# A change to a kernel

A Trainium2 kernel in raw Bass. Each change is traced through the code before it is run; then its result is given, and at the end why.

## The inputs

From the reference program:

~~~python
D_MODEL = 2048
BATCH = 1
SEQ = 512
DEPTH = 1
GRID_W = 64
CTX_LEN = 256
D_MIX = D_MODEL
D_FOURIER = D_MIX // 2
N_FOURIER_GROUPS = 4
FOURIER_GROUP = D_FOURIER // N_FOURIER_GROUPS
D_LRU = D_MIX - D_FOURIER
N_LRU_HEADS = 8
LRU_HEAD = D_LRU // N_LRU_HEADS
LRU_CONV = 4
LRU_C = 8.0
D_FF = 5632
FFN_CONV = 3
N_MOD = 6
EPS = 1e-6
POS_BASE = 10000.0
kernel_name = "hybrid_fourier_rglru_dit_block"
_drawn_inputs = setup_inputs
def setup_inputs(seed: int = 0) -> dict:
    key = jax.random.key(seed)
    ks = jax.random.split(key, 32)
    f32 = jnp.float32
    nrm = lambda k, shape, s: jax.random.normal(k, shape, f32) * s
    u = jax.random.uniform(ks[16], (DEPTH, 2, D_LRU), f32, 0.9, 0.999)
    a_base = u ** (1.0 / LRU_C)
    lam = jnp.log(a_base) - jnp.log1p(-a_base)
    return {
        "x": nrm(ks[0], (BATCH, SEQ, D_MODEL), 1.0),
        "c": nrm(ks[1], (BATCH, D_MODEL), 1.0),
        "ctx": nrm(ks[2], (BATCH, CTX_LEN, D_MODEL), 1.0),
        "c_ctx": nrm(ks[3], (D_MODEL,), 1.0),
        "w_ada": nrm(ks[4], (DEPTH, D_MODEL, N_MOD * D_MODEL), 0.5 * D_MODEL ** -0.5),
        "b_ada": nrm(ks[5], (DEPTH, N_MOD * D_MODEL), 0.01),
        "g_mix_pre": 1.0 + nrm(ks[6], (DEPTH, D_MODEL), 0.02),
        "g_mix_post": 1.0 + nrm(ks[7], (DEPTH, D_MODEL), 0.02),
        "g_ffn_pre": 1.0 + nrm(ks[8], (DEPTH, D_MODEL), 0.02),
        "g_ffn_post": 1.0 + nrm(ks[9], (DEPTH, D_MODEL), 0.02),
        "w_in": nrm(ks[10], (DEPTH, D_MODEL, D_FOURIER + 2 * D_LRU), D_MODEL ** -0.5),
        "conv_lru_w": nrm(ks[11], (DEPTH, LRU_CONV, D_LRU), LRU_CONV ** -0.5),
        "conv_lru_b": nrm(ks[12], (DEPTH, D_LRU), 0.01),
        "w_rec_gate": nrm(ks[13], (DEPTH, 2, N_LRU_HEADS, LRU_HEAD, LRU_HEAD), LRU_HEAD ** -0.5),
        "b_rec_gate": nrm(ks[14], (DEPTH, 2, D_LRU), 0.01),
        "w_in_gate": nrm(ks[15], (DEPTH, 2, N_LRU_HEADS, LRU_HEAD, LRU_HEAD), LRU_HEAD ** -0.5),
        "b_in_gate": nrm(ks[17], (DEPTH, 2, D_LRU), 0.01),
        "lru_lambda": lam,
        "w_fourier": nrm(ks[18], (DEPTH, N_FOURIER_GROUPS, FOURIER_GROUP, FOURIER_GROUP), FOURIER_GROUP ** -0.5),
        "b_fourier": nrm(ks[19], (DEPTH, D_FOURIER), 0.01),
        "w_out": nrm(ks[20], (DEPTH, D_MIX, D_MODEL), D_MIX ** -0.5),
        "w_up": nrm(ks[21], (DEPTH, D_MODEL, 2 * D_FF), D_MODEL ** -0.5),
        "conv_ffn_w": nrm(ks[22], (DEPTH, FFN_CONV, 2 * D_FF), FFN_CONV ** -0.5),
        "conv_ffn_b": nrm(ks[23], (DEPTH, 2 * D_FF), 0.01),
        "w_down": nrm(ks[24], (DEPTH, D_FF, D_MODEL), D_FF ** -0.5),
    }
def setup_inputs(seed=0):
    import zlib
    import numpy as np
    out = dict(_drawn_inputs(seed))
    spreads = {}
    factors = {'ctx': 5.817,
     'b_ada': 4.136,
     'g_mix_pre': 7.998,
     'g_mix_post': 8.0,
     'g_ffn_pre': 24.392,
     'g_ffn_post': 31.977,
     'conv_lru_b': 8.0,
     'b_rec_gate': 64.0,
     'b_in_gate': 64.0,
     'b_fourier': 64.0,
     'conv_ffn_b': 49.079}
    for name, (base, spread) in spreads.items():
        noise = np.random.default_rng([zlib.crc32(name.encode()), seed]).standard_normal(out[name].shape)
        drawn = base * np.exp(spread * noise) if base else spread * noise
        out[name] = __import__('jax').numpy.asarray(drawn.astype(out[name].dtype))
    for name, factor in factors.items():
        out[name] = (out[name] * factor).astype(out[name].dtype)
    return out
~~~

## The kernel

This version passes the check below. Parts that the changes do not touch are left out, as marked.

~~~python
from contextlib import ExitStack, contextmanager
import numpy as np
import concourse.bass as bass
from concourse import mybir
F32 = mybir.dt.float32
F32R = mybir.dt.float32r
ALU = mybir.AluOpType
ACT = mybir.ActivationFunctionType
ds = bass.ds
P = 128
D = 2048
KT = D // P
L = 512
C = 256
GRID = 64
HEADS = 8
GROUPS = 4
GW = 256
FT = 5632 // P
CH = 4
NCH = FT // CH
RING = 4
UNIT = 8 * P
NFREQ = L // 2 + 2
EPS = 1e-6
U_HEADS = 4 * HEADS
U_FOUR = 4 * GROUPS
U_OUT = 2 * KT
U_FFN = 2 * 2 * FT + NCH * KT // 2
UNITS = U_HEADS + U_FOUR + U_OUT + U_FFN
NADA = 4
ASLOTS = 4
ACOL = 256
NBG = (6 * D - NADA * 1024) // ACOL
BGU = KT // 2
LAST_ADA = NBG - 1
PAR = {}
NPAR = 0
for _name, _n in (("ones", P), ("ident", P), ("cond", 2 * KT), ("b_ada", 6 * KT), ("g_mix_pre", KT), ("g_mix_post", KT),
                  ("g_ffn_pre", KT), ("g_ffn_post", KT), ("lam", 2 * HEADS), ("b_fourier", 8), ("lru_conv_w", 4 * HEADS),
                  ("lru_conv_b", HEADS), ("gate_b", 4 * HEADS)):
    PAR[_name] = (NPAR, _n)
    NPAR += _n
LATE = {}
NPOS = NLATE = 0
for _name, _n in (("row_pos", 8 * (L // GRID)), ("col_pos", 8 * GRID), ("ffn_conv_w", 3 * 2 * FT), ("ffn_conv_b", 2 * FT)):
    LATE[_name] = (NLATE, _n)
    NLATE += _n
    if _name == "col_pos":
        NPOS = NLATE
class Chain:
    def __init__(self, eng, sem):
        self.eng, self.sem, self.base, self.k = eng, sem, 0, 0
    def step(self, ins):
        ins.then_inc(self.sem, 1)
        self.k += 1
    def wait(self):
        self.eng.wait_ge(self.sem, self.base + self.k)
    @contextmanager
    def loop(self, start, stop, per):
        first = self.base + self.k
        with self.eng.Fori(start, stop) as i:
            self.base, self.k = (i - start) * per + first, 0
            yield i
            assert self.k == per, (self.k, per)
        self.base, self.k = first + (stop - start) * per, 0
def build(nc, x_t, ctx_t, par_d, late_d, stream, ada0, adabg, gates_d, tabs_d, out_t):
    ctx = ExitStack()
    with ctx:
        def sem(name):
            return ctx.enter_context(nc.semaphore(name))
        def sbuf(stack, name, shape, dt=F32, side=None):
            return stack.enter_context(nc.sbuf_tensor(name, shape, dt, side=side))
# ... lines 74 to 85 left out
        def pcol(name, a=0, n=None):
            at, width = PAR[name]
            return par[:, ds(at + a, width if n is None else n)]
        def lcol(t, name, a=0, n=None):
            at, width = LATE[name]
            return t[:, ds(at + a, width if n is None else n)]
        def tile(t, k, a=0, b=L):
            return t[:, ds(k * L + a, b - a)]
# ... lines 94 to 100 left out
            sq0 = sbuf(s, "sq0", [P, 2, L])
            ss_x = sbuf(s, "ss_x", [P, L])
            ss_c = sbuf(s, "ss_c", [P, C])
            pos0 = sbuf(s, "pos0", [P, NPOS])
            ada_rows = sbuf(s, "ada_rows", [P, 512])
        mix = ExitStack()
        ada_raw = sbuf(mix, "ada_raw", [P, ASLOTS, 2 * ACOL], side="right")
        ada_acc = sbuf(mix, "ada_acc", [P, ACOL], side="right")
        with ExitStack() as late:
            y_lru = sbuf(late, "y_lru", [P, HEADS * L], side="right")
            with ExitStack() as s:
                sbuf(s, "hc_hi_kept", [P, KT, C])
                sbuf(s, "hc_lo_kept", [P, KT, C])
                xc = sbuf(s, "xc", [P, C + L])
# ... lines 115 to 156 left out
        bank = [ctx.enter_context(nc.psum_tensor(f"bank{i}", [P, 512], F32)) for i in range(8)]
# ... lines 158 to 160 left out
        hi_done, lo_done = sem("hi_done"), sem("lo_done")
# ... lines 162 to 164 left out
        ada_eaten, ada_summed, ada_read = sem("ada_eaten"), sem("ada_summed"), sem("ada_read")
# ... lines 166 to 175 left out
        tab_in, tab_hi, tab_lo = sem("tab_in"), sem("tab_hi"), sem("tab_lo")
        uf_done, uf_copied, eo_done, eo_rounded, eo_split = (
            sem(n) for n in ("uf_done", "uf_copied", "eo_done", "eo_rounded", "eo_split"))
        m_done, m_rounded, m_split = sem("m_done"), sem("m_rounded"), sem("m_split")
        nyq_done, nyq_read = sem("nyq_done"), sem("nyq_read")
        p_done, p_rounded, p_split = sem("p_done"), sem("p_rounded"), sem("p_split")
        yf_done, yf_read = sem("yf_done"), sem("yf_read")
# ... lines 183 to 189 left out
        ffn_round, ffn_split = sem("ffn_round"), sem("ffn_split")
        down_done, down_added = sem("down_done"), sem("down_added")
# ... lines 192 to 200 left out
        GATE_BANKS = ((3, 5), (6, 1))
        POOL_SUM = [k for k in range(KT) if k % 3 != 2]
        POOL_H2 = [k for k in range(KT) if k % 3 == 2]
        def shared(sems, pool_tiles, k):
            mine = k in pool_tiles
            return sems[mine], sum((j in pool_tiles) == mine for j in range(k + 1))
        R_FOUR = U_HEADS // RING
        R_OUT = R_FOUR + U_FOUR // RING
        R_FFN = R_OUT + U_OUT // RING
        ROUNDS = UNITS // RING
        ADA_ROUNDS = NADA * KT // RING
        @block.sync
        def _(sp):
            def load_unit(rnd, s):
                if isinstance(rnd, int) and rnd == 0:
                    sp.wait_ge(ada0_used, NADA * KT - RING + s + 1)
                else:
                    sp.wait_ge(lo_done, rnd * RING + s - 3)
                sp.dma_start(w_raw[:, s, :], stream[rnd * RING + s]).then_inc(raw_in[s], 16)
            def load_ada(chunk, q):
                if not (isinstance(chunk, int) and chunk == 0 and q < ASLOTS):
                    sp.wait_ge(ada_eaten, chunk * BGU + q - ASLOTS + 1)
                sp.dma_start(ada_raw[:, q % ASLOTS, :], adabg[chunk * BGU + q]).then_inc(ada_in[q % ASLOTS], 16)
            def load_ada0(r):
                for s in range(RING):
                    if not isinstance(r, int) or r > 0:
                        sp.wait_ge(ada0_used, r * RING + s - 3)
                    sp.dma_start(w_raw[:, s, :], ada0[r * RING + s]).then_inc(raw_in[s], 16)
            sp.dma_start(par[:, :], par_d).then_inc(par_in, 16)
            load_ada0(0)
# ... lines 231 to 255 left out
            for n in range(4):
                sp.dma_start(y_four[:, ds(n * 2 * NFREQ, 2 * NFREQ)], tabs_d[n]).then_inc(tab_in, 16)
            sp.dma_start(wf_raw[:, :], tabs_d[4, :, 0:2 * GW]).then_inc(tab_in, 16)
            for s in range(RING):
                load_unit(R_FOUR + 1, s)
            def four_loads(g):
                if not isinstance(g, int):
                    sp.wait_ge(tab_lo, g + 4)
                    sp.dma_start(wf_raw[:, :], tabs_d[g + 4, :, 0:2 * GW]).then_inc(tab_in, 16)
                for s in range(RING):
                    load_unit(g + R_FOUR + 2, s)
                    for q in range(4):
                        load_ada(g * 2 + HEADS + 1 + s // 2, 4 * (s % 2) + q)
            four_loads(0)
            with sp.Fori(1, GROUPS) as g:
                four_loads(g)
            sp.wait_ge(yc_ready, KT)
            def out_loads(i, chunks):
                for s in range(RING):
                    load_unit(i + R_OUT + 2, s)
                    for q in range(2 * chunks):
                        load_ada(i * 2 + HEADS + 2 * GROUPS + 1 + s * chunks // 4, 2 * chunks * s % BGU + q)
            for i in range(3):
                out_loads(i, 2)
                for j in ((0,), (1,), (2, 3))[i]:
                    sp.dma_start(x1[:, 4 * j:4 * j + 4, :], x_t[:, 4 * j:4 * j + 4, :]).then_inc(x_in[j], 16)
            sp.dma_start(late_par[:, :], late_d).then_inc(late_in, 16)
            with sp.Fori(3, KT // 2 - 1) as i:
                out_loads(i, 2)
            out_loads(KT // 2 - 1, 1)
            with sp.Fori(R_FFN + 2, ROUNDS) as r:
                for s in range(RING):
                    load_unit(r, s)
            for k in range(KT):
                sp.wait_ge(*shared(out_ready, POOL_SUM, k))
                sp.dma_start(out_t[:, k, :], x1[:, k, :]).then_inc(stored, 16)
            sp.wait_ge(stored, 16 * KT)
        @block.gpsimd
        def _(pool):
            def remainders(r):
                for s in range(RING):
                    pool.wait_ge(hi_done, r * RING + s + 1)
                    nc.gpsimd.tensor_tensor(w_lo[:, s, :], w_raw[:, s, :], w_hi[:, s, :].bitcast(F32),
                                            ALU.subtract).then_inc(lo_done, 1)
            with pool.Fori(0, R_OUT + 5) as r:
                remainders(r)
# ... lines 302 to 310 left out
            for n in range(len(POOL_H2) + 1):
                if n < len(POOL_H2):
                    k = POOL_H2[n]
                    nc.gpsimd.tensor_tensor(tile(acc, k), x1[:, k, :], ss1[:, :], ALU.mult).then_inc(h2_pre[1], 1)
                if n > 0:
                    k = POOL_H2[n - 1]
# ... lines 317 to 325 left out
        def _(act):
            chain = Chain(act, act_chain)
            sq_n = [0]
            def round_unit(rnd, s):
                act.wait_ge(raw_in[s], rnd * 16 + 16 * (ADA_ROUNDS + 1))
                nc.scalar.activation(w_hi[:, s, :], w_raw[:, s, :], ACT.Copy).then_inc(hi_done, 1)
            def square(dst, src, n):
                if not (isinstance(n, int) and n < 2):
                    act.wait_ge(sq_added, n - 1)
                nc.scalar.activation(dst, src, ACT.Square).then_inc(sq_done, 1)
            def std(n, rms):
                act.wait_ge(var_done, n + 1)
                nc.scalar.activation(rms, rms, ACT.Sqrt).then_inc(std_done, 1)
# ... lines 339 to 343 left out
            def copy_rows(c, half):
                act.wait_ge(ada0_used, 16 * c + 8 * half + 8)
                if c + half > 0:
                    act.wait_ge(turned, 2 * c + half)
                nc.scalar.activation(ada_rows[0:2, :], bank[half][0:2, :], ACT.Copy).then_inc(rows_copied, 1)
# ... lines 349 to 422 left out
            def round_table(n, dst, src):
                act.wait_ge(tab_in, 80 if isinstance(n, int) else n * 16 + 16)
                nc.scalar.activation(dst, src[:, 0:dst.shape[-1]], ACT.Copy).then_inc(tab_hi, 1)
            def fourier_input(g, t):
                n = g * 2 + t
                act.wait_ge(uf_done, n + 1)
                round_unit(g + R_FOUR + 1, 2 * t)
                round_unit(g + R_FOUR + 1, 2 * t + 1)
                if isinstance(g, int) and t == 0:
                    act.wait_ge(head_done, HEADS)
                else:
                    act.wait_ge(eo_split, n)
                nc.scalar.activation(u_sb[:, :], bank[t][:, :], ACT.Copy).then_inc(uf_copied, 1)
                act.wait_ge(eo_done, n + 1)
                if not (isinstance(g, int) and g == 0):
                    act.wait_ge(p_done, g)
                nc.scalar.activation(nyq[:, t, 0:1], u_sb[:, C:C + 1], ACT.Copy)
                nc.scalar.activation(eo_hi[:, t, :, :], eo[:, :, :], ACT.Copy).then_inc(eo_rounded, 1)
            def round_m(g):
                act.wait_ge(m_done, g + 1)
                for t in range(2):
                    nc.scalar.activation(m_hi[:, t, :], bank[6 + t][:, :], ACT.Copy).then_inc(m_rounded, 1)
            def round_p(g):
                act.wait_ge(p_done, g + 1)
                for t in range(2):
                    nc.scalar.activation(p_hi[:, t, :], bank[4 + t][:, :], ACT.Copy).then_inc(p_rounded, 1)
            def round_ycat(n, src):
                nc.scalar.activation(h_hi[:, n, :], src, ACT.Copy).then_inc(yc_rounded, 1)
# ... lines 451 to 500 left out
            def seed(f, src, dst, tile, done):
                nc.scalar.activation(dst, src, ACT.Identity, bias=lcol(late_par, "ffn_conv_b", tile, 1),
                                     scale=lcol(late_par, "ffn_conv_w", tile * 3 + 1, 1)).then_inc(done, 1)
            def round_act(q):
                nc.scalar.activation(act_hi[:, q, :], cg[:, q % 2, :], ACT.Copy).then_inc(ffn_round, 1)
            def pair(c, p, rnd):
                n = c * CH + p
                act.wait_ge(up_g, n + 1)
                round_unit(rnd, 0)
                round_unit(rnd, 1)
                if not (isinstance(c, int) and p == 0):
                    act.wait_ge(ffn_prod, n)
                    if p > 0 and not isinstance(c, int):
                        act.wait_ge(down_done, c * KT)
                    round_act((p - 1) % CH)
                if not (isinstance(c, int) and p < 2):
                    act.wait_ge(ffn_split, n - 1)
                seed(n, bank[2 * (p % 2)][:, :], cg[:, p % 2, :], n, seed_g)
                act.wait_ge(up_v, n + 1)
                round_unit(rnd, 2)
                round_unit(rnd, 3)
                seed(n, bank[2 * (p % 2) + 1][:, :], cv[:, :], n + FT, seed_v)
                act.wait_ge(conv_g, n + 1)
                nc.scalar.activation(cg[:, p % 2, :], cg[:, p % 2, :], ACT.Gelu_apprx_tanh).then_inc(ffn_gelu, 1)
            for p in range(CH):
                pair(0, p, R_FFN + p + 1)
            with act.Fori(1, NCH) as c:
                r0 = c * 6 + R_FFN - 2
                pair(c, 0, r0 + 1)
                for j in range(4):
                    act.wait_ge(down_done, c * KT + 4 * j + 4 - KT)
                    round_unit(r0 + 2 + j // 2, 2 * (j % 2))
                    round_unit(r0 + 2 + j // 2, 2 * (j % 2) + 1)
                for p in range(1, CH):
                    pair(c, p, r0 + 3 + p)
            act.wait_ge(ffn_prod, FT)
            round_act(CH - 1)
            act.wait_ge(ffn_split, FT)
            act.wait_ge(down_done, (NCH - 1) * KT + 4)
            round_unit(ROUNDS - 1, 0)
            round_unit(ROUNDS - 1, 1)
            act.wait_ge(down_done, (NCH - 1) * KT + 8)
            round_unit(ROUNDS - 1, 2)
            round_unit(ROUNDS - 1, 3)
            for m in range(KT):
                act.wait_ge(down_added, (NCH - 1) * KT + m + 1)
                square(cg[:, m % 2, :], tile(acc, m), m + 3 * KT)
            std(4, ss2[:, :])
        @block.tensor
        def _(pe):
            def three(out, w, w_l, v, v_l, start, stop):
                nc.tensor.matmul(out, w, v, start=start, stop=False)
                nc.tensor.matmul(out, w, v_l, start=False, stop=False)
                return nc.tensor.matmul(out, w_l, v, start=False, stop=stop)
            def unit(s, j):
                return w_hi[:, s, P * j:P * j + P], w_lo[:, s, P * j:P * j + P]
            def token_totals(ss, b):
                nc.tensor.matmul(b[:, 0:ss.shape[-1]], ones, ss, start=True, stop=True).then_inc(totals, 1)
            def ada_half(c, half):
                for q in range(8):
                    s = q % RING
                    pe.wait_ge(raw_in[s], c * 64 + 32 * half + 16 * (q // RING) + 16)
                    for i in range(2):
                        k = 2 * q + i
                        mm = nc.tensor.matmul(bank[half][0:2, :], csil[:, 2 * k:2 * k + 2], w_raw[:, s, 512 * i:512 * i + 512],
                                              start=k == 0, stop=k == KT - 1)
                    mm.then_inc(ada0_used, 1)
            def turn(c, half):
                pe.wait_ge(rows_copied, c * 2 + half + 1)
                if half == 0 and not (isinstance(c, int) and c == 0):
                    pe.wait_ge(mod_made, c)
                for j in range(4):
                    mm = nc.tensor.matmul(bank[5][:, 8 * half + 2 * j:8 * half + 2 * j + 2], ada_rows[0:2, P * j:P * j + P],
                                          ident[0:2, 0:2], start=True, stop=True)
                mm.then_inc(turned, 1)
            pe.wait_ge(csil_done, 1)
            ada_half(0, 0)
# ... lines 578 to 592 left out
            turn(NADA - 1, 1)
            def half_job(out, rnd, s, half, ready=None):
                pe.wait_ge(lo_done, rnd * RING + s + half + 1)
                for j in range(8):
                    k = 8 * half + j
                    if ready is not None:
                        pe.wait_ge(*ready(k))
                    w, w_l = unit(s + half, j)
                    mm = three(out, w, w_l, h_hi[:, k, :], h_lo[:, k, :], k == 0, k == KT - 1)
                return mm
            def job(out, rnd, s, ready=None):
                for half in range(2):
                    mm = half_job(out, rnd, s, half, ready)
                return mm
            def sum_ada(n, b):
                pe.wait_ge(ada_eaten, n * BGU + BGU)
                for j in range(2):
                    mm = nc.tensor.matmul(b[:, j:j + 1], ada_acc[:, P * j:P * j + P], ones[:, 0:1], start=True, stop=True)
                mm.then_inc(ada_summed, 1)
            def head(h):
                first = isinstance(h, int)
                for half in range(2):
                    pe.wait_ge(lo_done, h * RING + half + 1)
                    for j in range(8):
                        k = 8 * half + j
# ... lines 618 to 621 left out
                        mm = three(bank[2][:, 0:C], w, w_l, hc_hi[:, k, :], hc_lo[:, k, :], k == 0, k == KT - 1)
                mm.then_inc(ux_done, 1)
                if not first:
                    pe.wait_ge(gates_read, h * 2)
                sum_ada(h, bank[5])
                mm = job(bank[1][:, :], h, 2)
                mm.then_inc(ug_done, 1)
                pe.wait_ge(xc_split, h + 1)
                pe.wait_ge(gate_lo, h + 1)
                pe.wait_ge(ada_read, h + 1)
                for d in range(2):
                    xb, cb = GATE_BANKS[d]
# ... lines 634 to 638 left out
                    for t, (w, w_l) in enumerate(w2):
                        mm = three(bank[cb][:, C * t:C * t + C], w, w_l, xc_hi[:, 0:C], xc_lo[:, 0:C], True, True)
                    mm.then_inc(gates_done, 1)
            head(0)
            with pe.Fori(1, HEADS) as h:
                head(h)
            def weights_dft(g):
                pe.wait_ge(tab_lo, g + 5 if not isinstance(g, int) else 3)
                if not isinstance(g, int):
                    pe.wait_ge(m_split, g * 2)
                for t in range(2):
                    for cs in range(2):
                        for j in range(2):
                            at = slice(GW * j + P * t, GW * j + P * t + P)
                            mm = three(bank[6 + t][:, GW * cs:GW * cs + GW], chan_hi[:, cs, at], chan_lo[:, cs, at],
                                       wf_hi[:, j, :], wf_lo[:, j, :], j == 0, j == 1)
                mm.then_inc(m_done, 1)
            def channel_mix(g):
                pe.wait_ge(eo_split, g * 2 + 2)
                pe.wait_ge(m_split, g * 2 + 2)
                for dt in range(2):
                    for t in range(2):
                        for i, m in enumerate((m_hi, m_lo)):
                            mm = nc.tensor.matmul(bank[2][:, 2 * dt:2 * dt + 2], m[:, t, P * dt:P * dt + P], nyq[:, t, :],
                                                  start=(t == 0 and i == 0), stop=(t == 1 and i == 1))
                mm.then_inc(nyq_done, 1)
                for cs in range(2):
                    for nt in range(2):
                        for t in range(2):
                            at = slice(P * nt, P * nt + P)
                            mm = three(bank[4 + cs][:, GW * nt:GW * nt + GW], eo_hi[:, t, cs, at], eo_lo[:, t, cs, at],
                                       m_hi[:, t, GW * cs:GW * cs + GW], m_lo[:, t, GW * cs:GW * cs + GW], t == 0, t == 1)
                mm.then_inc(p_done, 1)
            def token_dft(g, g_next=True):
                pe.wait_ge(p_split, g * 2 + 2)
                pe.wait_ge(nyq_read, g + 1)
                pe.wait_ge(m_split, g * 2 + (4 if g_next else 2))
                for dt in range(2):
                    for cs in range(2):
                        out = bank[(2, 6)[dt] + cs]
                        for nt in range(2):
                            at = slice(GW * nt + P * dt, GW * nt + P * dt + P)
                            f = slice(NFREQ * nt, NFREQ * nt + NFREQ)
                            mm = three(out[:, 0:NFREQ], p_hi[:, cs, at], p_lo[:, cs, at],
                                       tok_hi[:, cs, f], tok_lo[:, cs, f], nt == 0, nt == 1)
                mm.then_inc(yf_done, 1)
            def fourier_tile(g, t):
                job(bank[t][:, :], g + R_FOUR, 2 * t).then_inc(uf_done, 1)
            fourier_tile(0, 0)
            pe.wait_ge(gates_read, 2 * HEADS)
            sum_ada(HEADS, bank[3])
            fourier_tile(0, 1)
            weights_dft(0)
            sum_ada(HEADS + 1, bank[4])
            with pe.Fori(1, GROUPS) as g:
                pe.wait_ge(uf_copied, g * 2 - 1)
                fourier_tile(g, 0)
                pe.wait_ge(ada_read, g * 2 + HEADS)
                channel_mix(g - 1)
                weights_dft(g)
                sum_ada(g * 2 + HEADS, bank[3])
                pe.wait_ge(uf_copied, g * 2)
                fourier_tile(g, 1)
                pe.wait_ge(ada_read, g * 2 + HEADS + 1)
                token_dft(g - 1)
                sum_ada(g * 2 + HEADS + 1, bank[4])
            pe.wait_ge(ada_read, HEADS + 2 * GROUPS)
            channel_mix(GROUPS - 1)
            pe.wait_ge(uf_copied, 2 * GROUPS)
            half_job(bank[0][:, :], R_OUT, 0, 0, lambda k: (yc_ready, k + 1))
            token_dft(GROUPS - 1, False)
            half_job(bank[1][:, :], R_OUT, 2, 0)
            half_job(bank[0][:, :], R_OUT, 0, 1, lambda k: (yc_ready, k + 1)).then_inc(y_done, 1)
            half_job(bank[1][:, :], R_OUT, 2, 1).then_inc(y_done, 1)
            AT_OUT = HEADS + 2 * GROUPS
            sum_ada(AT_OUT, bank[3])
            with pe.Fori(1, KT // 2) as i:
                for t in range(2):
                    pe.wait_ge(sq_done, i * 2 + t - 1 + 2 * KT)
                    job(bank[t][:, :], i + R_OUT, 2 * t).then_inc(y_done, 1)
                    pe.wait_ge(ada_read, i * 2 + AT_OUT - 1 + t)
                    sum_ada(i * 2 + AT_OUT - 1 + t, bank[3])
            pe.wait_ge(sq_added, 3 * KT)
            token_totals(ss1[:, :], bank[6])
            for k in range(KT):
                pe.wait_ge(x1_squared, k + 1)
                nc.tensor.matmul(bank[5][:, :], ones, sq1[:, k % 2, :], start=k == 0,
                                 stop=k == KT - 1).then_inc(x1_summed if k < KT - 1 else totals, 1)
            def up_pair(c, p, rnd, ready=None):
                n = c * CH + p
                if not (isinstance(c, int) and c == 0 and p < 2):
                    pe.wait_ge(conv_v, n - 1)
                b = 2 * (p % 2)
                job(bank[b][:, :], rnd, 0, ready).then_inc(up_g, 1)
                job(bank[b + 1][:, :], rnd, 2).then_inc(up_v, 1)
            def down(c, rnd):
                pe.wait_ge(ffn_split, c * CH + CH)
                for m in range(KT):
                    s, u = m // 2 % RING, m // 2
                    if m % 2 == 0:
                        pe.wait_ge(lo_done, rnd * RING + u + 1)
                    if not (isinstance(c, int) and c == 0 and m < 4):
                        pe.wait_ge(down_added, c * KT + m - 3)
                    for k in range(CH):
                        w, w_l = unit(s, CH * (m % 2) + k)
                        mm = three(bank[4 + m % 4][:, :], w, w_l, act_hi[:, k, :], act_lo[:, k, :], k == 0, k == CH - 1)
                    mm.then_inc(down_done, 1)
            for p in range(CH):
                up_pair(0, p, R_FFN + p, (lambda k: shared(h2_ready, POOL_H2, k)) if p == 0 else None)
                if p == 0:
                    sum_ada(LAST_ADA, bank[4])
            up_pair(1, 0, R_FFN + CH)
            pe.wait_ge(ada_read, NBG)
            down(0, R_FFN + CH + 1)
            for p in range(1, CH):
                up_pair(1, p, R_FFN + CH + 2 + p)
            with pe.Fori(2, NCH) as c:
                r0 = c * 6 + R_FFN - 2
                up_pair(c, 0, r0)
                down(c - 1, r0 + 1)
                for p in range(1, CH):
                    up_pair(c, p, r0 + 2 + p)
            down(NCH - 1, ROUNDS - 2)
            pe.wait_ge(sq_added, 4 * KT)
            token_totals(ss2[:, :], bank[0])
        @block.vector
        def _(dve):
            chain = Chain(dve, dve_chain)
            v = nc.vector
            def add_square(ss, sq, n, first=False):
                dve.wait_ge(sq_done, n + 1)
                if first:
                    v.tensor_copy(ss, sq).then_inc(sq_added, 1)
                else:
                    dve.wait_ge(sq_added, n)
                    v.tensor_tensor(ss, ss, sq, ALU.add).then_inc(sq_added, 1)
            def inverse_rms(n, b, rms):
                dve.wait_ge(totals, n + 1)
                v.tensor_scalar(rms, b[:, 0:rms.shape[-1]], 1.0 / D, EPS, ALU.mult, ALU.add).then_inc(var_done, 1)
                dve.wait_ge(std_done, n + 1)
                v.reciprocal(rms, rms).then_inc(rms_done, 1)
                dve.wait_ge(rms_done, n + 1)
            def take_ada(n, b):
                dve.wait_ge(ada_summed, n + 1)
                at = n * 2 + 2 * KT
                v.tensor_tensor(mod_x[:, ds(at, 2)], b[:, 0:2], pcol("b_ada", at, 2), ALU.add).then_inc(ada_read, 1)
            def eat_ada(n, q0, q1):
                for q in range(q0, q1):
                    dve.wait_ge(ada_in[q % ASLOTS], n * (16 * BGU // ASLOTS) + 16 * (q // ASLOTS) + 16)
                    for i in range(2):
                        k = 2 * q + i
                        rows, scale = ada_raw[:, q % ASLOTS, ACOL * i:ACOL * i + ACOL], csil[:, 2 * k:2 * k + 1]
                        if k == 0:
                            ins = v.tensor_scalar(ada_acc[:, :], rows, scale, None, ALU.mult)
                        else:
                            if i == 0:
                                dve.wait_ge(ada_eaten, n * BGU + q)
                            else:
                                chain.wait()
                            ins = v.scalar_tensor_tensor(ada_acc[:, :], rows, scale, ada_acc[:, :], ALU.mult, ALU.add)
                        if i == 0:
                            chain.step(ins)
                        else:
                            ins.then_inc(ada_eaten, 1)
            t1, t2, t3 = (small[:, 96 + 16 * i:112 + 16 * i] for i in range(3))
            dve.wait_ge(csig_done, 1)
# ... lines 805 to 836 left out
            def part(t, c):
                return t[:, 0:2 * KT].rearrange("p (h k) -> p h k", h=2)[:, :, 4 * c:4 * c + 4]
# ... lines 839 to 924 left out
            def split_table(n, hi, lo, src):
                dve.wait_ge(tab_hi, n + 1)
                v.tensor_tensor(lo, src[:, 0:hi.shape[-1]], hi.bitcast(F32), ALU.subtract).then_inc(tab_lo, 1)
            def fourier_input(g, t):
                n = g * 2 + t
                dve.wait_ge(uf_copied, n + 1)
                if not (isinstance(g, int) and t == 0):
                    dve.wait_ge(eo_split, n)
                if not isinstance(g, int) and t == 0:
                    chain.wait()
                u, rev = u_sb[:, 1:C], u_sb[:, L - 1:C:-1]
                chain.step(v.tensor_tensor(eo[:, 0, 1:C], u, rev, ALU.add))
                chain.step(v.tensor_tensor(eo[:, 1, 1:C], u, rev, ALU.subtract))
                v.tensor_copy(eo[:, 0, 0:1], u_sb[:, 0:1]).then_inc(eo_done, 1)
                dve.wait_ge(eo_rounded, n + 1)
                chain.step(v.tensor_tensor(nyq[:, t, 1:2], u_sb[:, C:C + 1], nyq[:, t, 0:1].bitcast(F32), ALU.subtract))
                v.tensor_tensor(eo_lo[:, t, :, :], eo[:, :, :], eo_hi[:, t, :, :].bitcast(F32), ALU.subtract).then_inc(eo_split, 1)
            def split_m(g):
                for t in range(2):
                    dve.wait_ge(m_rounded, g * 2 + t + 1)
                    v.tensor_tensor(m_lo[:, t, :], bank[6 + t][:, :], m_hi[:, t, :].bitcast(F32), ALU.subtract).then_inc(m_split, 1)
            def split_p(g):
                for t in range(2):
                    dve.wait_ge(p_rounded, g * 2 + t + 1)
                    v.tensor_tensor(p_lo[:, t, :], bank[4 + t][:, :], p_hi[:, t, :].bitcast(F32), ALU.subtract).then_inc(p_split, 1)
            def read_nyq(g):
                dve.wait_ge(nyq_done, g + 1)
                v.tensor_copy(nyq_p[:, 0:4], bank[2][:, 0:4]).then_inc(nyq_read, 1)
                dve.wait_ge(nyq_read, g + 1)
                two = nyq_p[:, 0:4].rearrange("p (d c) -> p d c", c=2)
                chain.step(v.tensor_tensor(nyq_p[:, 4:6], two[:, :, 0], two[:, :, 1], ALU.add))
                chain.wait()
                bias = pcol("b_fourier", g * 2, 2)
                chain.step(v.tensor_tensor(nyq_p[:, 6:8], bias, nyq_p[:, 4:6], ALU.add))
                chain.step(v.tensor_tensor(nyq_p[:, 8:10], bias, nyq_p[:, 4:6], ALU.subtract))
            def fourier_output(g, g_next=True):
                dve.wait_ge(yf_done, g + 1)
                cosine = eo[:, :, :].rearrange("p t c -> p (t c)")
                dve.wait_ge(eo_split, g * 2 + (4 if g_next else 2))
                for dt in range(2):
                    a, b = bank[(2, 6)[dt]], bank[(3, 7)[dt]]
                    chain.wait()
                    for odd in range(2):
                        chain.step(v.tensor_scalar(cosine[:, odd:NFREQ:2], a[:, odd:NFREQ:2],
                                                   nyq_p[:, 6 + 2 * odd + dt:7 + 2 * odd + dt], None, ALU.add))
                    chain.wait()
                    n = g * 2 + dt
                    v.tensor_tensor(tile(y_four, n, 0, C), cosine[:, 0:C], b[:, 0:C], ALU.subtract)
                    chain.step(v.tensor_copy(tile(y_four, n, C, C + 1), cosine[:, C:C + 1]))
                    last = v.tensor_tensor(tile(y_four, n, C + 1, L), cosine[:, C - 1:0:-1], b[:, C - 1:0:-1], ALU.add)
                    if dt == 0:
                        chain.step(last)
                last.then_inc(yf_read, 1)
                clear_odd()
            def clear_odd():
                chain.wait()
                chain.step(v.memset(eo[:, 1, 0:1], 0.0))
# ... lines 982 to 985 left out
            dve.wait_ge(head_done, HEADS)
            clear_odd()
            fourier_input(0, 0)
            for n in range(2):
                split_table(n + 3, tok_hi[:, n, :], tok_lo[:, n, :], y_four[:, ds((n + 2) * 2 * NFREQ, 2 * NFREQ)])
            take_ada(HEADS, bank[3])
            eat_ada(HEADS + 1, 0, BGU)
            fourier_input(0, 1)
            split_m(0)
            take_ada(HEADS + 1, bank[4])
            with chain.loop(1, GROUPS, 16 + 6 + 3 + 8) as g:
                eat_ada(g * 2 + HEADS, 0, BGU)
                split_table(g + 4, *wf_all, wf_raw)
                fourier_input(g, 0)
                read_nyq(g - 1)
                split_p(g - 1)
                split_m(g)
                take_ada(g * 2 + HEADS, bank[3])
                eat_ada(g * 2 + HEADS + 1, 0, BGU)
                fourier_input(g, 1)
                fourier_output(g - 1)
                take_ada(g * 2 + HEADS + 1, bank[4])
            def split_ycat(n, src):
                dve.wait_ge(yc_rounded, n + 1)
                v.tensor_tensor(h_lo[:, n, :], src, h_hi[:, n, :].bitcast(F32), ALU.subtract).then_inc(yc_ready, 1)
            for n in range(4):
                split_ycat(n, tile(y_lru, n))
            read_nyq(GROUPS - 1)
            split_p(GROUPS - 1)
            for n in range(4, HEADS):
                split_ycat(n, tile(y_lru, n))
            fourier_output(GROUPS - 1, False)
            for n in range(8):
                split_ycat(HEADS + n, tile(y_four, n))
            AT_OUT = HEADS + 2 * GROUPS
            def out_tiles(i, ada=2):
                for t in range(2):
                    m = i * 2 + t
                    first = isinstance(i, int) and m == 0
                    if first:
                        eat_ada(AT_OUT, 0, BGU)
                    add_square(ss1[:, :], sq1[:, t, :], m + 2 * KT, first=first)
                    if not first:
                        take_ada(m + AT_OUT - 1, bank[3])
                        if t < ada:
                            eat_ada(m + AT_OUT, 0, BGU)
            out_tiles(0)
            with chain.loop(1, KT // 2 - 1, 16) as i:
                out_tiles(i)
            dve.wait_ge(late_in, 16)
            chain.step(v.tensor_tensor(gain_y, mod_x[:, 2 * KT:3 * KT], pcol("g_mix_post"), ALU.mult))
            out_tiles(KT // 2 - 1, 1)
            dve.wait_ge(ada_read, LAST_ADA)
            chain.step(v.scalar_tensor_tensor(gain_f, mod_x[:, 4 * KT:5 * KT], 1.0, pcol("g_ffn_pre"), ALU.add, ALU.mult))
            inverse_rms(2, bank[6], ss1[:, :])
            dve.wait_ge(x_posed, 8)
            for k in range(KT):
                ins = v.scalar_tensor_tensor(tile(acc, k), tile(acc, k), gain_y[:, k:k + 1], ss1[:, :], ALU.mult, ALU.mult)
                if k in POOL_SUM:
# ... lines 1045 to 1056 left out
                                           ALU.mult, ALU.mult).then_inc(h2_pre[0], 1)
                if n > 0:
                    k = mine[n - 1]
                    dve.wait_ge(h2_rounded[0], n)
                    v.scalar_tensor_tensor(h_lo[:, k, :], tile(acc, k), mod_x[:, 3 * KT + k:3 * KT + k + 1],
                                           h_hi[:, k, :].bitcast(F32), ALU.add, ALU.subtract).then_inc(h2_ready[0], 1)
            eat_ada(LAST_ADA, 0, BGU)
            def convolve_ffn(b, dst, tile_no, done):
                chain.step(v.scalar_tensor_tensor(dst[:, 1:L], b[:, 0:L - 1], lcol(late_par, "ffn_conv_w", tile_no * 3, 1), dst[:, 1:L],
                                                  ALU.mult, ALU.add))
                chain.wait()
                v.scalar_tensor_tensor(dst[:, 0:L - 1], b[:, 1:L], lcol(late_par, "ffn_conv_w", tile_no * 3 + 2, 1), dst[:, 0:L - 1],
                                       ALU.mult, ALU.add).then_inc(done, 1)
            def split_act(n, q):
                dve.wait_ge(ffn_round, n + 1)
                v.tensor_tensor(act_lo[:, q, :], cg[:, q % 2, :], act_hi[:, q, :].bitcast(F32), ALU.subtract).then_inc(ffn_split, 1)
            def pair(c, p):
                n = c * CH + p
                if not (isinstance(c, int) and n == 0):
                    split_act(n - 1, (p - 1) % CH)
                dve.wait_ge(seed_g, n + 1)
                convolve_ffn(bank[2 * (p % 2)], cg[:, p % 2, :], n, conv_g)
                dve.wait_ge(seed_v, n + 1)
                convolve_ffn(bank[2 * (p % 2) + 1], cv[:, :], n + FT, conv_v)
                dve.wait_ge(conv_v, n + 1)
                dve.wait_ge(ffn_gelu, n + 1)
                v.tensor_tensor(cg[:, p % 2, :], cg[:, p % 2, :], cv[:, :], ALU.mult).then_inc(ffn_prod, 1)
            def add_down(c, m):
                dve.wait_ge(down_done, c * KT + m + 1)
                if isinstance(c, int) and c == 0:
                    v.tensor_copy(tile(acc, m), bank[4 + m % 4][:, :]).then_inc(down_added, 1)
                else:
                    v.tensor_tensor(tile(acc, m), tile(acc, m), bank[4 + m % 4][:, :], ALU.add).then_inc(down_added, 1)
            def chunk(c):
                pair(c, 0)
                for m in range(KT):
                    add_down(c - 1, m)
                for p in range(1, CH):
                    pair(c, p)
            for p in range(CH):
                pair(0, p)
                if p == 0:
                    take_ada(LAST_ADA, bank[4])
                    dve.wait_ge(ada_read, NBG)
                    chain.step(v.tensor_tensor(gain_d, mod_x[:, 5 * KT:6 * KT], pcol("g_ffn_post"), ALU.mult))
            chunk(1)
            with chain.loop(2, NCH, 2 * CH) as c:
                chunk(c)
            split_act(FT - 1, CH - 1)
# ... lines 1106 to 1141 left out
def columns(a):
    a = a.reshape(-1, P, *a.shape[1:])
    return np.moveaxis(a, 1, 0).reshape(P, -1)
def kernel(**inputs):
# ... lines 1146 to 1149 left out
    def feature_tiles(x):
        return np.ascontiguousarray(x.T.reshape(KT, P, -1).transpose(1, 0, 2))
    def units16(m):
        return m.reshape(2, 8, P, -1, P).transpose(3, 0, 2, 1, 4).reshape(-1, 2, P, UNIT)
# ... lines 1154 to 1194 left out
    args = [nc.dram_tensor(n, val.shape, F32, kind="ExternalInput").ap() for n, val in arrays.items()]
    out = nc.dram_tensor("out_t", (P, KT, L), F32, kind="ExternalOutput").ap()
# ... lines 1197 to 1201 left out
~~~

## The check

Each version is built for the chip and then run in the instruction-level simulator with its race detector on. The run must end, and the outputs must be finite and agree with the reference within bounds. A version can fail by a data race, a semaphore race, a deadlock, NaN or inf, wrong values, a read of memory that it has not written, or a refusal by the build. The simulator fills memory that was never written with NaN and refuses most reads of bytes that still belong to an earlier tile. The race detector takes semaphore waits and drains, with what follows from them, as order. Queue order serves between TensorE's matmuls and transposes, except in the row-tile case below; on another engine it does not order a compute instruction's write after an earlier compute instruction's read, whatever the distance. It also counts as data races, when nothing orders them, two engines on one PSUM bank and 32-partition quadrant, reads included; two matmuls from different row tiles of one tiling mode into one bank and quadrant; and two Pool instructions in which different Q7 cores both read or both write the same 16 partitions, the cores being counted from each operand's start partition. A wait on an engine's compute instruction covers its earlier compute instructions. Most reads of SBUF or PSUM bytes last written under another tensor's name are refused, padding included.

## Change 1, to the kernel above

~~~diff
--- before.py
+++ after.py
@@ -33,7 +33,7 @@
 ACOL = 256
 NBG = (6 * D - NADA * 1024) // ACOL
 BGU = KT // 2
-LAST_ADA = NBG - 1
+FFN_ADA = NBG - 2
 PAR = {}
 NPAR = 0
 for _name, _n in (("ones", P), ("ident", P), ("cond", 2 * KT), ("b_ada", 6 * KT), ("g_mix_pre", KT), ("g_mix_post", KT),
@@ -260,15 +260,15 @@
                 load_unit(R_FOUR + 1, s)
             def four_loads(g):
                 if not isinstance(g, int):
-                    sp.wait_ge(tab_lo, g + 4)
-                    sp.dma_start(wf_raw[:, :], tabs_d[g + 4, :, 0:2 * GW]).then_inc(tab_in, 16)
+                    sp.wait_ge(tab_lo, g + 5)
+                    sp.dma_start(wf_raw[:, :], tabs_d[g + 5, :, 0:2 * GW]).then_inc(tab_in, 16)
                 for s in range(RING):
                     load_unit(g + R_FOUR + 2, s)
                     for q in range(4):
                         load_ada(g * 2 + HEADS + 1 + s // 2, 4 * (s % 2) + q)
-            four_loads(0)
-            with sp.Fori(1, GROUPS) as g:
+            with sp.Fori(0, GROUPS - 1) as g:
                 four_loads(g)
+            four_loads(GROUPS - 1)
             sp.wait_ge(yc_ready, KT)
             def out_loads(i, chunks):
                 for s in range(RING):
@@ -659,7 +659,7 @@
                 for dt in range(2):
                     for t in range(2):
                         for i, m in enumerate((m_hi, m_lo)):
-                            mm = nc.tensor.matmul(bank[2][:, 2 * dt:2 * dt + 2], m[:, t, P * dt:P * dt + P], nyq[:, t, :],
+                            mm = nc.tensor.matmul(bank[1][:, 2 * dt:2 * dt + 2], m[:, t, P * dt:P * dt + P], nyq[:, t, :],
                                                   start=(t == 0 and i == 0), stop=(t == 1 and i == 1))
                 mm.then_inc(nyq_done, 1)
                 for cs in range(2):
@@ -671,7 +671,6 @@
                 mm.then_inc(p_done, 1)
             def token_dft(g, g_next=True):
                 pe.wait_ge(p_split, g * 2 + 2)
-                pe.wait_ge(nyq_read, g + 1)
                 pe.wait_ge(m_split, g * 2 + (4 if g_next else 2))
                 for dt in range(2):
                     for cs in range(2):
@@ -689,28 +688,30 @@
             sum_ada(HEADS, bank[3])
             fourier_tile(0, 1)
             weights_dft(0)
-            sum_ada(HEADS + 1, bank[4])
             with pe.Fori(1, GROUPS) as g:
                 pe.wait_ge(uf_copied, g * 2 - 1)
                 fourier_tile(g, 0)
+                pe.wait_ge(ada_read, g * 2 + HEADS - 1)
+                channel_mix(g - 1)
+                pe.wait_ge(eo_split, g * 2 + 1)
+                weights_dft(g)
+                sum_ada(g * 2 + HEADS - 1, bank[3])
+                pe.wait_ge(nyq_read, g)
+                fourier_tile(g, 1)
                 pe.wait_ge(ada_read, g * 2 + HEADS)
-                channel_mix(g - 1)
-                weights_dft(g)
-                sum_ada(g * 2 + HEADS, bank[3])
-                pe.wait_ge(uf_copied, g * 2)
-                fourier_tile(g, 1)
-                pe.wait_ge(ada_read, g * 2 + HEADS + 1)
                 token_dft(g - 1)
-                sum_ada(g * 2 + HEADS + 1, bank[4])
-            pe.wait_ge(ada_read, HEADS + 2 * GROUPS)
+                sum_ada(g * 2 + HEADS, bank[4])
+            pe.wait_ge(ada_read, HEADS + 2 * GROUPS - 1)
             channel_mix(GROUPS - 1)
             pe.wait_ge(uf_copied, 2 * GROUPS)
             half_job(bank[0][:, :], R_OUT, 0, 0, lambda k: (yc_ready, k + 1))
+            pe.wait_ge(yf_read, GROUPS - 1)
             token_dft(GROUPS - 1, False)
+            pe.wait_ge(nyq_read, GROUPS)
             half_job(bank[1][:, :], R_OUT, 2, 0)
             half_job(bank[0][:, :], R_OUT, 0, 1, lambda k: (yc_ready, k + 1)).then_inc(y_done, 1)
             half_job(bank[1][:, :], R_OUT, 2, 1).then_inc(y_done, 1)
-            AT_OUT = HEADS + 2 * GROUPS
+            AT_OUT = HEADS + 2 * GROUPS - 1
             sum_ada(AT_OUT, bank[3])
             with pe.Fori(1, KT // 2) as i:
                 for t in range(2):
@@ -731,9 +732,10 @@
                 b = 2 * (p % 2)
                 job(bank[b][:, :], rnd, 0, ready).then_inc(up_g, 1)
                 job(bank[b + 1][:, :], rnd, 2).then_inc(up_v, 1)
-            def down(c, rnd):
-                pe.wait_ge(ffn_split, c * CH + CH)
-                for m in range(KT):
+            def down(c, rnd, at=0):
+                if at == 0:
+                    pe.wait_ge(ffn_split, c * CH + CH)
+                for m in range(at, KT):
                     s, u = m // 2 % RING, m // 2
                     if m % 2 == 0:
                         pe.wait_ge(lo_done, rnd * RING + u + 1)
@@ -745,8 +747,8 @@
                     mm.then_inc(down_done, 1)
             for p in range(CH):
                 up_pair(0, p, R_FFN + p, (lambda k: shared(h2_ready, POOL_H2, k)) if p == 0 else None)
-                if p == 0:
-                    sum_ada(LAST_ADA, bank[4])
+                if p < 2:
+                    sum_ada(FFN_ADA + p, bank[4 + p])
             up_pair(1, 0, R_FFN + CH)
             pe.wait_ge(ada_read, NBG)
             down(0, R_FFN + CH + 1)
@@ -758,7 +760,18 @@
                 down(c - 1, r0 + 1)
                 for p in range(1, CH):
                     up_pair(c, p, r0 + 2 + p)
-            down(NCH - 1, ROUNDS - 2)
+            c, rnd = NCH - 1, ROUNDS - 2
+            pe.wait_ge(ffn_split, FT - 1)
+            for m in range(4):
+                pe.wait_ge(lo_done, rnd * RING + m // 2 + 1)
+                pe.wait_ge(down_added, c * KT + m - 3)
+                for k in range(CH - 1):
+                    three(bank[4 + m][:, :], *unit(m // 2, CH * (m % 2) + k), act_hi[:, k, :], act_lo[:, k, :], k == 0, False)
+            pe.wait_ge(ffn_split, FT)
+            for m in range(4):
+                three(bank[4 + m][:, :], *unit(m // 2, CH * (m % 2) + CH - 1), act_hi[:, CH - 1, :], act_lo[:, CH - 1, :],
+                      False, True).then_inc(down_done, 1)
+            down(c, rnd, 4)
             pe.wait_ge(sq_added, 4 * KT)
             token_totals(ss2[:, :], bank[0])
         @block.vector
@@ -949,7 +962,7 @@
                     v.tensor_tensor(p_lo[:, t, :], bank[4 + t][:, :], p_hi[:, t, :].bitcast(F32), ALU.subtract).then_inc(p_split, 1)
             def read_nyq(g):
                 dve.wait_ge(nyq_done, g + 1)
-                v.tensor_copy(nyq_p[:, 0:4], bank[2][:, 0:4]).then_inc(nyq_read, 1)
+                v.tensor_copy(nyq_p[:, 0:4], bank[1][:, 0:4]).then_inc(nyq_read, 1)
                 dve.wait_ge(nyq_read, g + 1)
                 two = nyq_p[:, 0:4].rearrange("p (d c) -> p d c", c=2)
                 chain.step(v.tensor_tensor(nyq_p[:, 4:6], two[:, :, 0], two[:, :, 1], ALU.add))
@@ -989,22 +1002,20 @@
             for n in range(2):
                 split_table(n + 3, tok_hi[:, n, :], tok_lo[:, n, :], y_four[:, ds((n + 2) * 2 * NFREQ, 2 * NFREQ)])
             take_ada(HEADS, bank[3])
-            eat_ada(HEADS + 1, 0, BGU)
             fourier_input(0, 1)
             split_m(0)
-            take_ada(HEADS + 1, bank[4])
             with chain.loop(1, GROUPS, 16 + 6 + 3 + 8) as g:
-                eat_ada(g * 2 + HEADS, 0, BGU)
+                eat_ada(g * 2 + HEADS - 1, 0, BGU)
                 split_table(g + 4, *wf_all, wf_raw)
                 fourier_input(g, 0)
                 read_nyq(g - 1)
                 split_p(g - 1)
                 split_m(g)
-                take_ada(g * 2 + HEADS, bank[3])
-                eat_ada(g * 2 + HEADS + 1, 0, BGU)
+                take_ada(g * 2 + HEADS - 1, bank[3])
+                eat_ada(g * 2 + HEADS, 0, BGU)
                 fourier_input(g, 1)
+                take_ada(g * 2 + HEADS, bank[4])
                 fourier_output(g - 1)
-                take_ada(g * 2 + HEADS + 1, bank[4])
             def split_ycat(n, src):
                 dve.wait_ge(yc_rounded, n + 1)
                 v.tensor_tensor(h_lo[:, n, :], src, h_hi[:, n, :].bitcast(F32), ALU.subtract).then_inc(yc_ready, 1)
@@ -1017,25 +1028,25 @@
             fourier_output(GROUPS - 1, False)
             for n in range(8):
                 split_ycat(HEADS + n, tile(y_four, n))
-            AT_OUT = HEADS + 2 * GROUPS
+            AT_OUT = HEADS + 2 * GROUPS - 1
             def out_tiles(i, ada=2):
                 for t in range(2):
                     m = i * 2 + t
                     first = isinstance(i, int) and m == 0
                     if first:
                         eat_ada(AT_OUT, 0, BGU)
-                    add_square(ss1[:, :], sq1[:, t, :], m + 2 * KT, first=first)
-                    if not first:
+                    else:
                         take_ada(m + AT_OUT - 1, bank[3])
                         if t < ada:
                             eat_ada(m + AT_OUT, 0, BGU)
+                    add_square(ss1[:, :], sq1[:, t, :], m + 2 * KT, first=first)
             out_tiles(0)
             with chain.loop(1, KT // 2 - 1, 16) as i:
                 out_tiles(i)
             dve.wait_ge(late_in, 16)
             chain.step(v.tensor_tensor(gain_y, mod_x[:, 2 * KT:3 * KT], pcol("g_mix_post"), ALU.mult))
             out_tiles(KT // 2 - 1, 1)
-            dve.wait_ge(ada_read, LAST_ADA)
+            dve.wait_ge(ada_read, FFN_ADA)
             chain.step(v.scalar_tensor_tensor(gain_f, mod_x[:, 4 * KT:5 * KT], 1.0, pcol("g_ffn_pre"), ALU.add, ALU.mult))
             inverse_rms(2, bank[6], ss1[:, :])
             dve.wait_ge(x_posed, 8)
@@ -1060,7 +1071,7 @@
                     dve.wait_ge(h2_rounded[0], n)
                     v.scalar_tensor_tensor(h_lo[:, k, :], tile(acc, k), mod_x[:, 3 * KT + k:3 * KT + k + 1],
                                            h_hi[:, k, :].bitcast(F32), ALU.add, ALU.subtract).then_inc(h2_ready[0], 1)
-            eat_ada(LAST_ADA, 0, BGU)
+            eat_ada(FFN_ADA, 0, BGU)
             def convolve_ffn(b, dst, tile_no, done):
                 chain.step(v.scalar_tensor_tensor(dst[:, 1:L], b[:, 0:L - 1], lcol(late_par, "ffn_conv_w", tile_no * 3, 1), dst[:, 1:L],
                                                   ALU.mult, ALU.add))
@@ -1095,8 +1106,11 @@
                     pair(c, p)
             for p in range(CH):
                 pair(0, p)
+                if p < 2:
+                    take_ada(FFN_ADA + p, bank[4 + p])
                 if p == 0:
-                    take_ada(LAST_ADA, bank[4])
+                    eat_ada(FFN_ADA + 1, 0, BGU)
+                elif p == 1:
                     dve.wait_ge(ada_read, NBG)
                     chain.step(v.tensor_tensor(gain_d, mod_x[:, 5 * KT:6 * KT], pcol("g_ffn_post"), ALU.mult))
             chunk(1)
~~~

### Trace

1. The hunks, in the diff's order.
 - `LAST_ADA` = NBG-1 becomes `FFN_ADA` = NBG-2. NBG = (12288-4096)/256 = 32, so FFN_ADA = 30.
 - SP `four_loads`: loop range 0..2 with an int call for 3; `wf_raw`, `tab_lo`, `tabs_d` index g+5.
 - `channel_mix`: Nyquist sums move from bank 2 to bank 1; `token_dft` loses its `nyq_read` wait.
 - PE Fourier part: chunk indices one lower, banks 3 and 4, new waits on `eo_split`, `nyq_read` and `yf_read`; the `uf_copied` wait for g*2 goes.
 - PE `AT_OUT` becomes 15.
 - `down` gains `at`; FFN chunks 30 and 31 are summed into banks 4 and 5; the last `down` is split in two parts.
 - DVE: `read_nyq` from bank 1; Fourier `eat_ada`/`take_ada` shifted; `out_tiles` reordered; chunk 31 eaten after `pair(0, 0)` and taken after `pair(0, 1)`.
 - SP `out_loads` and `load_ada` are not altered.

2. Chunk counts. PE sums 8 before the loop, 9..14 for g=1..3, 15 at `AT_OUT`, then `i * 2 + AT_OUT - 1 + t`: 16 at i=1,t=0 and 29 at i=7,t=1, then 30 and 31. DVE takes the same sequence: at m=1 `take_ada(15)`, at m=15 `take_ada(29)`, then 30 and 31. Each of the 32 chunks is summed and taken once, in order. Eats agree: 15 at m=0, m+15 up to 29 at m=14, none at m=15 since t=1 is not below ada=1.

3. `wf_raw` loads. Passes g=0,1,2 wait `tab_lo` 5, 6, 7 and read `tabs_d[5..7]`, the same loads as before; the int call for 3 loads none. Is the buffer free at g=0? `tab_lo` 5 follows every split of the first five tables, and each split follows its rounding, so the readers are done. The ACT wait for n=5 is 96 = 80+16, which agrees.

4. Does SP stall dangerously in the Fourier part, now that chunk 9 is eaten at the start of loop g=1? Pass g=0 issues the wf load, unit (10,0), chunk 9 q0..3 (waits 69..72, chunk 8), unit (10,1), then chunk 9 q4, which waits 73. DVE reaches `eat_ada(9)` after `fourier_input(0, 1)` and `split_m(0)`. These need units of rounds 8 and 9 and table 2, all issued already. Chunk 10 q4 waits 81, met by `eat_ada(10)` late in g=1; all four units of round 10 and `tabs_d[5]` are issued before that. No cycle here.

5. Pass 3 of `four_loads` loads units of round 13 and chunks 15, 16. Chunk 15 q4 waits 121, which needs `eat_ada(15)` in `out_tiles(0)`, after all `split_ycat`. Units (13,2) and (13,3) are therefore held until then. Rounding them into w_hi slots 2 and 3 must follow the matmuls on round 12, signalled only by `y_done`, and `y_done` follows `yc_ready` 16. Nothing before `eat_ada(15)` can need them. The hidden ACT lines do not decide this.

6. Bank 1. Does `channel_mix(g - 1)` overwrite a tile not yet copied? It waits `eo_split` 2g, which DVE increments after `uf_copied` 2g, so the removed wait is covered. `fourier_tile(g, 1)` waits `nyq_read` g, so the Nyquist read is done. In the tail, `half_job(bank[1]...)` follows `pe.wait_ge(nyq_read, GROUPS)`.

7. Banks 3, 6, 7. `weights_dft(g)` and the sum in bank 3 must follow `fourier_output(g-2)`. `pe.wait_ge(eo_split, g * 2 + 1)` is raised by `fourier_input(g, 0)`, which DVE issues after `fourier_output(g-2)`, and a wait on an engine's compute instruction covers its earlier compute instructions. `token_dft(3)` has the new `yf_read` wait. Bank 4's chunk sum is read before the next `channel_mix` by `ada_read` 2g+HEADS+1. These places close.

8. Out projection, DVE at tile m: `take_ada(m+14)` needs PE `job` m, which waits for squares up to tile m-2. ACT's square of tile m-2 needs adds only up to m-4, and DVE has added through m-1. The reorder makes no cycle.

9. Now the end of the SP ada stream. `out_loads(6, 2)`: unit (20,3) is issued, then chunk 30 q4..7 wait 241..244, i.e. chunk 30 q0..3 eaten. DVE `eat_ada(FFN_ADA, 0, BGU)` stands after the h2 work, before `pair(0, 0)`. The h2 stage needs no unit beyond those issued (R_FFN = 20), and the up job of pair 0 uses round 20, so this advances.

10. `out_loads(KT // 2 - 1, 1)`: i=7, round 7+12+2 = 21 = R_FFN+1; chunk 14+17+0 = 31; q = 2s and 2s+1. The wait is `ada_eaten` ≥ 248+q-3.
 - s=0: unit (21,0), then q0,1 wait 245, 246.
 - s=1: unit (21,1), then q2,3 wait 247, 248.
 - s=2: unit (21,2), then q4 waits 249.
 - s=3: unit (21,3) is issued only after q4 and q5.
 Chunks 0..30 give exactly 31*8 = 248. A value of 249 therefore needs chunk 31's q0 to have been eaten.

11. Who eats chunk 31? Only `eat_ada(FFN_ADA + 1, 0, BGU)`, under `if p == 0:` after `pair(0, 0)` and `take_ada(30)`. So does `pair(0, 0)` need unit (21,3)? DVE's pair waits `dve.wait_ge(seed_v, n + 1)`, i.e. 1. ACT's `pair(0, 0, 21)` runs `act.wait_ge(up_v, n + 1)`, `round_unit(rnd, 2)`, `round_unit(rnd, 3)`, and only then the seed that increments `seed_v`. `round_unit(21, 3)` waits `raw_in[3]` ≥ 336 + 16*17 = 608, which counts 16 ada0 loads plus units of rounds 0..21 in slot 3: 38*16 = 608. That needs the load of (21,3).

12. Could another load supply it? The following SP loop starts at `R_FFN + 2` = 22, and slot 3 has no other loader after `load_ada0`. Unit (21,3) comes only from `out_loads(7, 1)`. The cycle is: SP waits `ada_eaten` 249 from DVE; DVE waits `seed_v` 1 from ACT; ACT waits `raw_in[3]` 608 from SP. In the earlier code chunk 31 was eaten before `pair(0, 0)`, so SP could finish first.

13. Remaining places. The split `down` accumulates k=0..2 in banks 4..7 with start at k=0 and adds k=3 later; each bank holds one group, and `down_added` guards each. Bank 5's sum for chunk 31 is read before `down(0)` through `ada_read` NBG. Neither matters before the stall.

14. Weighing: the three-engine cycle in steps 10 to 12 holds on every schedule, and no data or semaphore race was found in the Fourier or out stages that run before it. The forecast is that the run stops in the first FFN pair, with SP on `ada_eaten`, DVE on `seed_v` and ACT on `raw_in[3]`.

Verdict before the run: it deadlocks (chance of passing: 3 in 100).

### Result

The version deadlocked.

~~~text
DeadlockException: Deadlock detected!
simulate(): machine quiescent with 47 timeline(s) still parked — deadlock:
  core 0 I-1113: parked on SemWait { wait: SyncWait { sync_type: semaphore, id: 112, ant_name: Some("hi_done"), wait_mode: sem_ge_reg, wait_value: None, wait_reg: Some("Pool_tmp_1110") }, receive_overhead_ns: 35 }
  core 0 I-1772: parked on SemWait { wait: SyncWait { sync_type: semaphore, id: 111, ant_name: Some("raw_in3"), wait_mode: sem_ge_imm, wait_value: Some(608), wait_reg: None }, receive_overhead_ns: 8 }
  core 0 I-3707: parked on SemWait { wait: SyncWait { sync_type: semaphore, id: 113, ant_name: Some("lo_done"), wait_mode: sem_ge_imm, wait_value: Some(88), wait_reg: None }, receive_overhead_ns: 29 }
[cut]
~~~

## Trying a fix

Steps 10 to 12 found this fault. `raw_in3` at 608 is ACT's `round_unit(21, 3)`, and `lo_done` at 88 is PE's wait for unit (21,3); the cut list hides SP and DVE. The repair issues round 21 before chunk 31's loads, which keeps the later eating.

~~~diff
--- before.py
+++ after.py
@@ -283,5 +283,8 @@
             with sp.Fori(3, KT // 2 - 1) as i:
                 out_loads(i, 2)
-            out_loads(KT // 2 - 1, 1)
+            for s in range(RING):
+                load_unit(R_FFN + 1, s)
+            for q in range(BGU):
+                load_ada(NBG - 1, q)
             with sp.Fori(R_FFN + 2, ROUNDS) as r:
                 for s in range(RING):
~~~

Unit (21,3) now waits only for `lo_done` 84, so `pair(0, 0)` can finish and chunk 31 be eaten. SP passes its last wait, 252, before round 22, which nothing up to that eating needs. Load counts and order per semaphore stay the same. Recounting the early last `down`, banks 4 and 5 and the chain totals shows no second fault; a race in code after the stall or in left-out lines remains possible. Chance of passing: 88 in 100.

The patched version failed with a data race.

~~~text
RaceCondition: Single-core race (core 0)
WRITE(act_lo) without proper synchronization with prior op WRITE(ada_acc) which is DVE instruction #1076, but this WRITE is only synchronized with DVE instructions through #1075.
Prior Instruction I-7053 : DVE TensorScalarPtr wait:S[dve_chain]>=482 out=[dt.float32@ada_acc_set:[[256, 128], [1, 256]]] in=[dt.float32@ada_raw_set+1792:[[2048, 128], [1, 256]], dt.float32@csil_set+30:[[32, 128], [1, 1]], dt.float32@ada_acc_set:[[256, 128], [1, 256]]] op0=AluOpType.mult reverse0=False op1=AluOpType.add reverse1=False apply_transpose=False is_tensor_scalar_addr=False is_scalar_tensor_tensor=True is_tensor_tensor_scan=False negate_second_output=False  update:S[ada_eaten]++1
[cut]
~~~

### A second try, on top of the first

The first cause was right: the stall is gone and a race it hid now shows. `I-7053` reads `csil_set+30`, so k = 15: the last step of an `eat_ada`. Its `ada_eaten` is DVE instruction 1076, while the `act_lo` write is ordered only through 1075, the chain wait inside that step. That fits chunk 31, eaten between `pair(0, 0)` and `split_act(0, 0)`, with `act_lo` likely laid over `ada_acc`. The change moved that eating, and also put the sum and `take_ada` of chunk 31 behind that split, so PE would read `ada_acc` too late. A bare wait on `ada_eaten` would leave that. A repair must eat chunk 31 before `pair(0, 0)`, sum it before `up_pair(0, 1)`, whose `up_g` ACT awaits, and take it before the split.

~~~diff
--- before.py
+++ after.py
@@ -751,6 +751,7 @@
             for p in range(CH):
                 up_pair(0, p, R_FFN + p, (lambda k: shared(h2_ready, POOL_H2, k)) if p == 0 else None)
-                if p < 2:
-                    sum_ada(FFN_ADA + p, bank[4 + p])
+                if p == 0:
+                    for n in range(2):
+                        sum_ada(FFN_ADA + n, bank[4 + n])
             up_pair(1, 0, R_FFN + CH)
             pe.wait_ge(ada_read, NBG)
@@ -1076,4 +1077,6 @@
                                            h_hi[:, k, :].bitcast(F32), ALU.add, ALU.subtract).then_inc(h2_ready[0], 1)
             eat_ada(FFN_ADA, 0, BGU)
+            take_ada(FFN_ADA, bank[4])
+            eat_ada(FFN_ADA + 1, 0, BGU)
             def convolve_ffn(b, dst, tile_no, done):
                 chain.step(v.scalar_tensor_tensor(dst[:, 1:L], b[:, 0:L - 1], lcol(late_par, "ffn_conv_w", tile_no * 3, 1), dst[:, 1:L],
@@ -1110,9 +1113,6 @@
             for p in range(CH):
                 pair(0, p)
-                if p < 2:
-                    take_ada(FFN_ADA + p, bank[4 + p])
                 if p == 0:
-                    eat_ada(FFN_ADA + 1, 0, BGU)
-                elif p == 1:
+                    take_ada(FFN_ADA + 1, bank[5])
                     dve.wait_ge(ada_read, NBG)
                     chain.step(v.tensor_tensor(gain_d, mod_x[:, 5 * KT:6 * KT], pcol("g_ffn_post"), ALU.mult))
~~~

Chunk 30's sum follows `up_pair(0, 0)`, which needs nothing from DVE's pair, so DVE can take it and eat chunk 31; PE's wait for 256 is then met. The take's `ada_summed` 32 orders `act_lo` after both the last `ada_acc` write and PE's read, and ACT's later writes keep their former order. Chain counts follow the code and the loops are untouched. Left for a hidden fault is the split last `down`, which recounts cleanly. Chance of passing: 88 in 100.

The patched version passed the check.

The run confirms the patched version in the simulator, not on a chip. The patch cures both faults but adds more order than needed: DVE takes chunk 30 and eats chunk 31 before `pair(0, 0)`, and PE waits for that before `up_pair(0, 1)`. It gives up the change's late eating. With chunk 31 eaten before `pair(0, 0)` again, the first patch's new order of SP's loads is no longer needed against the stall. "A repair must eat chunk 31 before `pair(0, 0)`" is false, and so is that the sum must come before `up_pair(0, 1)`: with the buffers placed as here, the split needs eating and sum only before itself. Nor had the change put PE's sum behind that split: nothing ordered the two, so PE could read `ada_acc` too late. The allocations of `act_lo` are left out, but the message, which reports a race between the writes of `act_lo` and `ada_acc`, shows that they share bytes.

## Why change 1 failed

Two rules decide the case. First, one queue issues in program order: a load that waits for a buffer also holds every later load, so the stage that frees the buffer must not need any of those. The code's waits give this rule. Before the change, `eat_ada(LAST_ADA, 0, BGU)` stood ahead of the first pair and freed SP. A chip would hang too; the Trainium skill's guide to debugging hangs lists an unsatisfiable set of semaphore waits among the usual causes.

Second, bytes may pass to another buffer only after something that orders their last write and their last read first, here a semaphore wait. On DVE, queue order alone does not give this. Before the change, `take_ada(LAST_ADA, bank[4])` came ahead of `split_act(0, 0)`. Its wait on `ada_summed` followed PE's sum, which had itself waited on `ada_eaten` for the whole chunk. Moving the take of chunk 31 behind `pair(0, 1)` removed that cover, and the deadlock hid the loss.

The trace in hindsight. The forecast of a deadlock was right, and steps 10 to 12 decided it; SP's and DVE's parked waits are not printed, but the code gives them as `ada_eaten` 249 and `seed_v` 1. The trace stopped looking at buffers once it had the stall: step 13 followed bank 5 for chunk 31, but not the memory of `ada_acc`, where the second fault lay. Step 5 argued without the hidden ACT lines, and the runs got past that place. The split last `down` of step 13 first ran in the patched version, which passed.

To carry over. When a consumer of one stream is moved behind a stage that needs another stream, check whether one queue issues both interleaved: compare the buffer wait in front of each remaining load with the count reachable before that stage. Then check which later buffers may reuse the memory of the moved work, and which wait now covers its last write and its last read.
